# A change to a kernel

A Trainium2 kernel in raw Bass. Each change is traced through the code before it is run; then its result is given, and at the end why.

## The inputs

From the reference program:

~~~python
D_MODEL = 1024
BATCH = 1
SEQ = 1024
DEPTH = 1
CHUNK = 64
HEAD_DIM = 64
N_BRANCH = 4
BRANCH_WIDTH = D_MODEL // N_BRANCH
CONV_WIDTH = 3
SC_WIDTH = BRANCH_WIDTH
SB_HEADS = BRANCH_WIDTH // HEAD_DIM
SB_WIDTH = SB_HEADS * HEAD_DIM
SB_BLOCK = 128
RW_HEADS = BRANCH_WIDTH // HEAD_DIM
RW_WIDTH = RW_HEADS * HEAD_DIM
RW_DECAY_LORA = 64
RW_A_LORA = 64
RW_GATE_LORA = 128
RW_GN_EPS = 64e-5
RW_DECAY_SCALE = math.exp(-0.5)
SG_GROUPS = 4
SG_WIDTH = BRANCH_WIDTH
SG_GROUP_WIDTH = SG_WIDTH // SG_GROUPS
SG_CHUNK = 128
D_FF = ((8 * D_MODEL // 3 + 127) // 128) * 128
RMS_EPS = 1e-6
LN_EPS = 1e-5
SC_OFF = 0
SB_OFF = SC_OFF + 3 * SC_WIDTH
RW_OFF = SB_OFF + 3 * SB_WIDTH
RW_COLS = 3 * RW_WIDTH + RW_DECAY_LORA + RW_A_LORA + RW_GATE_LORA
SG_OFF = RW_OFF + RW_COLS
GATE_OFF = SG_OFF + 2 * SG_WIDTH
IN_COLS = GATE_OFF + N_BRANCH * D_MODEL
D_MIX = D_MODEL
A_HEAD_DIM = 64
A_HEADS = (D_MIX // 2) // A_HEAD_DIM
A_WIDTH = A_HEADS * A_HEAD_DIM
BLOCK = 128
B_HEADS = 8
def setup_inputs(seed=0):
    out = dict(first_inputs(seed))
    for name, value in second_inputs(seed + 1).items():
        if name != "x":
            out[name + "_2"] = value
    return out
def setup_inputs(seed=0):
    import zlib
    import numpy as np
    out = dict(_drawn_inputs(seed))
    spreads = {}
    factors = {'gate_b': 3.707,
     'rw_w2': 4.082,
     'rw_a0': 7.69,
     'rw_k_k': 8.0,
     'rw_k_a': 6.841,
     'rw_gn_g': 7.526,
     'rw_gn_b': 8.0,
     'sg_ln_g': 8.0,
     'sg_ln_b': 8.0,
     'sg_b': 6.434,
     'ffn_norm_g': 2.807,
     'rel_bias_2': 8.0,
     'norm_gain_2': 6.438,
     'a_q_gain_2': 8.0,
     'a_k_gain_2': 8.0,
     'q_c_gain_2': 8.0,
     'kv_c_gain_2': 8.0,
     'qn_gain_2': 8.0,
     'qr_gain_2': 8.0,
     'kn_gain_2': 8.0,
     'kr_gain_2': 8.0}
    for name, (base, spread) in spreads.items():
        noise = np.random.default_rng([zlib.crc32(name.encode()), seed]).standard_normal(out[name].shape)
        drawn = base * np.exp(spread * noise) if base else spread * noise
        out[name] = jnp.asarray(drawn.astype(out[name].dtype))
    for name, factor in factors.items():
        out[name] = (out[name] * factor).astype(out[name].dtype)
    return out
~~~

## The kernel

This version passes the check below. Parts that the changes do not touch are left out, as marked.

~~~python
import math
from contextlib import ExitStack
import numpy as np
import concourse.bass as bass
from concourse import mybir
P = 128
T = 1024
D = 1024
KT = D // P
HALF = 512
NB = T // P
BW = 256
# ... lines 13 to 49 left out
T_BR = 56
# ... lines 51 to 60 left out
P_BR = 56
P_WO = P_BR + 32
# ... lines 63 to 76 left out
def outs_through(t):
    if t < T_BR:
        return t + 1
    if t < T_WO:
        return P_BR + MERGE_ORDER.index((t - T_BR, 3)) + 1
# ... lines 82 to 108 left out
def block_dmas(t):
    if T_BR <= t < T_WO or t == T_IN2 + IN2_ORDER.index(19) or t == T_UQ:
# ... lines 111 to 121 left out
MERGE_ORDER = [(0, 0), (0, 1), (1, 0), (1, 1), (0, 2), (1, 2), (0, 3), (1, 3)] + \
    [(d, n) for d in range(2, KT) for n in range(4)]
def merge_adds(q):
    return sum(n > 0 for _, n in MERGE_ORDER[:q + 1])
PRM_DMAS = 15 + 6 + 2
PAR_DMAS = 2 + 6
SEMS = (
# ... lines 129 to 137 left out
    "rk_post1", "rk_chain", "rk_local", "rk_state", "rk_y", "rk_y_sb", "rk_yc", "rk_yc_sb", "rk_yc_sq", "rk_var",
# ... lines 139 to 148 left out
def hybrid_layers(nc, x, mix_norm_g, w_in, gate_b, sc_conv_w, sc_out, sb_out, rw_mu, rw_w0, rw_w2,
# ... lines 150 to 157 left out
    with ExitStack() as ctx:
        base = [-(-nc.sbuf_base // 32) * 32]
        def at(name, shape, dtype, offset):
            return nc.alloc_sbuf_tensor_at(name, shape, dtype, offset=offset)
# ... lines 162 to 191 left out
        X0 = base[0]
        x_t = at("x_t", [P, KT, T], F32, X0)
        W0 = X0 + 32768
# ... lines 195 to 197 left out
        H0 = W0 + 24576
        h_hi = at("h_hi", [P, KT, T], FR, H0)
        h_lo = at("h_lo", [P, KT, T], FR, H0 + 32768)
        A0 = H0 + 65536
        K = 1024
        sg_stats = at("sg_stats", [P, P], F32, A0 + 66 * K)
        x_tok = at("x_tok", [P, NB, D], F32, A0)
        squares = at("squares", [P, 2, T], F32, A0 + 40 * K)
        mix_row = at("mix_row", [KT, P], F32, A0 + 64 * K)
        tok_ss = small[:, 96:104]
        tok_rs = small[:, 104:112]
        prm = at("prm", [P, 3, P], F32, A0 + 32 * K)
        sg_w_raw = at("sg_w_raw", [P, 4, P], F32, A0 + 36 * K)
        y_a = at("y_a", [P, BT, T], F32, A0)
        y_d = at("y_d", [P, BT, T], F32, A0 + 8 * K)
        q_sb = at("q_sb", [P, BT, T], F32, A0 + 16 * K)
        k_sb = at("k_sb", [P, BT, T], F32, A0 + 24 * K)
        v_sb = at("v_sb", [P, NB, BW], F32, A0 + 32 * K)
        y_b = at("y_b", [P, BT, T], F32, A0 + 40 * K)
        y_c = at("y_c", [P, BT, T], F32, A0 + 48 * K)
        zr = at("zr", [P, 8, T], F32, X0)
        sc_c = at("sc_c", [P, BT, T], F32, A0 + 48 * K)
        sc_cx = at("sc_cx", [P, BT, T], F32, A0 + 56 * K)
        vt_sb = at("vt_sb", [P, BT, T], F32, A0 + 56 * K)
        vt_sg = at("vt_sg", [P, BT, T], F32, A0 + 56 * K)
        v_sg = at("v_sg", [P, NB, BW], F32, A0 + 40 * K)
        w_sg = at("w_sg", [P, 4, P], F32, A0 + 64 * K)
        sg_bias_t = at("sg_bias_t", [P, BT, P], F32, A0 + 66 * K + 512)
        gate_out = at("gate_out", [P, 2, T], F32, A0 + 56 * K)
        sb_sig = at("sb_sig", [P, 2, 2, T], F32, X0)
        sb_keep = at("sb_keep", [P, 2, T], F32, X0 + 16 * K)
        sb_run = at("sb_run", [P, 2, T], F32, X0 + 24 * K)
        sb_pt = at("sb_pt", [P, 2 * NB, P], F32, A0 + 48 * K)
        rk_kk = at("rk_kk", [P, T], F32, A0 + 16 * K)
        rk_l = at("rk_l", [P, T], F32, A0 + 20 * K)
        rk_lx = at("rk_lx", [P, T], F32, A0 + 24 * K)
        rk_e = [at(f"rk_e{ft}", [P, T], F32, A0 + o * K) for ft, o in enumerate((28, 56))]
        rk_f = [at(f"rk_f{ft}", [P, T], F32, A0 + o * K) for ft, o in enumerate((32, 60))]
        rk_a = [at(f"rk_a{ft}", [P, T], F32, A0 + o * K) for ft, o in enumerate((36, 52))]
        rk_b = [at(f"rk_b{ft}", [P, T], F32, A0 + o * K) for ft, o in enumerate((48, 64))]
        rk_vb = [zr[:, 6, :], rk_lx[:, :]]
        tok = [NB, P]
        blocks = [2, NB, C]
        a_tok = [at(f"a_tok{ft}", [P] + tok, F32, H0 + o * K) for ft, o in enumerate((0, 52))]
        b_tok = [at(f"b_tok{ft}", [P] + tok, F32, H0 + o * K) for ft, o in enumerate((4, 56))]
        k_tok = [at(f"k_tok{ft}", [P] + tok, F32, H0 + o * K) for ft, o in enumerate((8, 60))]
        v_tok = [at(f"v_tok{ft}", [P] + tok, F32, o) for ft, o in enumerate((H0 + 12 * K, A0 + 28 * K))]
        m_t = at("m_t", [P] + blocks, F32, H0 + 16 * K)
        inv = at("inv", [P] + blocks, F32, H0 + 20 * K)
        m_lv = [at(f"m_lv{z}", [P] + blocks, F32, H0 + (24 + 4 * z) * K) for z in range(2)]
        m_p = at("m_p", [P] + blocks, F32, H0 + 32 * K)
        inv_t = [at(f"inv_t{ft}", [P] + blocks, F32, o) for ft, o in enumerate((H0 + 36 * K, A0 + 16 * K))]
        n_t = [at(f"n_t{ft}", [P] + blocks, F32, o) for ft, o in enumerate((H0 + 40 * K, A0 + 20 * K))]
        rk_t = [at(f"rk_t{ft}", [P] + blocks, F32, o) for ft, o in enumerate((H0 + 44 * K, X0 + 16 * K))]
        rb_t = [at(f"rb_t{ft}", [P] + blocks, F32, o) for ft, o in enumerate((H0 + 48 * K, A0 + 32 * K))]
        nv = [at(f"nv{ft}", [P] + blocks, F32, A0 + o * K) for ft, o in enumerate((36, 52))]
        xa = [at(f"xa{ft}", [P] + blocks, F32, A0 + o * K) for ft, o in enumerate((48, 64))]
        xnv = [at(f"xnv{ft}", [P] + blocks, F32, X0 + o * K) for ft, o in enumerate((8, 12))]
        s_step = [at(f"s_step{ft}", [P, 2, NB, C], F32, A0 + o * K) for ft, o in enumerate((56, 60))]
        s_all = at("s_all", [P, NCH, 2, C], F32, H0 + 24 * K)
        y_sb = [zr[:, ft, :] for ft in range(2)]
        yc = [zr[:, 2 + ft, :] for ft in range(2)]
        yc_sq = [zr[:, 4 + ft, :] for ft in range(2)]
        y_rstd = [at(f"y_rstd{ft}", [P, T], F32, H0 + (28, 44)[ft] * K) for ft in range(2)]
        y_hi = [at(f"y_hi{j}", [P, T], FR, H0 + o * K) for j, o in enumerate((0, 36, 16, 20, 4, 8, 28, 44))]
        y_lo = [at(f"y_lo{j}", [P, T], FR, o * K + (A0 if j < 4 else H0))
                for j, o in enumerate((0, 4, 8, 12, 12, 24, 48, 56))]
# ... lines 265 to 270 stand in the diff
        m_lo = at("m_lo", [P, KT, T], FR, A0 + 32 * K)
        x_back = at("x_back", [P, 2, T], F32, H0 + 56 * K)
        x_mid = at("x_mid", [P, KT, T], F32, A0)
        hid = at("hid", [P, 4, T], F32, A0 + 32 * K)
        g_hi = at("g_hi", [P, 2, T], FR, X0)
        g_lo = at("g_lo", [P, 2, T], FR, X0 + 8 * K)
        q_2 = at("q_2", [P, 4, T], F32, X0)
        k_2 = at("k_2", [P, 4, T], F32, X0 + 16 * K)
        v_2 = at("v_2", [P, NB, 512], F32, A0)
        z_a = at("z_a", [P, 4, T], F32, A0 + 16 * K)
        vt_2 = at("vt_2", [P, 4, T], F32, A0 + 32 * K)
        z_b = at("z_b", [P, 4, T], F32, A0 + 32 * K)
        c_q = at("c_q", [P, 2, T], F32, A0 + 48 * K)
        c_kv = at("c_kv", [P, T], F32, A0 + 56 * K)
        k_rope = at("k_rope", [P, T], F32, A0 + 60 * K)
        nsq = at("nsq", [P, T], F32, A0 + 64 * K)
        nrt = at("nrt", [P, T], F32, A0 + 44 * K)
        sum_0 = ones_row
        sum_1 = at("sum_1", [P, T], F32, A0 + 44 * K)
        in_scale = ones_row
        fin_gain = small[:, 72:80]
        fin_weight = small[:, 88:96]
        mid_sq = at("mid_sq", [P, T], F32, A0 + 64 * K)
        end_sq = at("end_sq", [P, 4, T], F32, X0 + 16 * K)
        pos_i = at("pos_i", [P, T], I32, A0 + 32 * K)
        ang = at("ang", [P, T], F32, A0 + 36 * K)
        turns = at("turns", [P, T], F32, A0 + 40 * K)
        table_0 = w_raw
        table = at("table", [P, 2, 2, T], F32, H0 + 48 * K)
        buckets = at("buckets", [33, 1152], F32, A0 + 56 * K)
        bias_vec = at("bias_vec", [HEADS_A, 1152], F32, A0 + 48 * K)
        att_s = at("att_s", [P, 4, 2, T], F32, H0)
        att_pt = at("att_pt", [P, 2, 2 * NB, P], F32, H0 + 32 * K)
        cq_hi = at("cq_hi", [P, 2, T], FR, H0 + 20 * K)
        cq_lo = at("cq_lo", [P, 2, T], FR, H0 + 28 * K)
        ckv_hi = at("ckv_hi", [P, 1, T], FR, A0 + 64 * K)
        ckv_lo = at("ckv_lo", [P, 1, T], FR, A0 + 56 * K)
        hsq = at("hsq", [P, 2, T], F32, H0)
        hrt = at("hrt", [P, 2, T], F32, H0 + 8 * K)
        rope_tmp = at("rope_tmp", [P, T], F32, H0 + 16 * K)
        k_tmp = at("k_tmp", [P, T], F32, A0 + 64 * K)
        q_rope = at("q_rope", [P, 2, T], F32, H0 + 36 * K)
        k_tile = at("k_tile", [P, 4, 2, T], F32, X0)
        q_tile = [at(f"q_tile{j}", [P, 2, T], F32, o + 8 * K * (j % 2))
                  for j, o in enumerate((H0 + 48 * K, H0 + 48 * K, A0 + 48 * K, A0 + 48 * K))]
        v_b = at("v_b", [P, NB, 512], F32, A0)
        causal = ones_row
        mix_hi = at("mix_hi", [P, KT, T], FR, X0)
        mix_lo = at("mix_lo", [P, KT, T], FR, A0 + 16 * K)
        x_back2 = at("x_back2", [P, 2, T], F32, H0)
        x_out = at("x_out", [P, 2, T], F32, H0 + 8 * K)
        out_tok = at("out_tok", [P, 2, NB, P], F32, H0 + 16 * K)
        gp = ctx.enter_context(nc.psum_tensor("gp", [P, 2, T], F32))
        sm = ctx.enter_context(nc.psum_tensor("sm", [P, 4, HALF], F32))
        s = {name: ctx.enter_context(nc.semaphore(name)) for name in SEMS}
        block = ctx.enter_context(nc.Block())
        def x_landed(n):
            return s[("x_in0", "x_in1", "x_back0", "x_back1")[n // 2]]
        def pcol(name, n=0):
            c = ROWS[name] + n
            return col[:, c:c + 1]
        def raw_block(slot, k, a=0, b=None):
            n = 1024 // k
            return w_raw[:, slot, 0:k * n].rearrange("p (k c) -> p k c", k=k)[:, :, a:b]
        def weight_dmas(t):
            def tile(w, c, n=P):
                return w[:, c:c + n].rearrange("(k p) c -> p k c", p=P)
            z = t % 2
            if t < T_BR:
                n = IN_ORDER[t] if t < T_GATE else 24 + t - T_GATE if t < T_RW else 12 + RW_ORDER[t - T_RW]
                return [(raw_block(z, 8), tile(w_in[0], P * n))]
            if t < T_WO:
                return [(w_raw[:, z, 256 * n:256 * n + 256].rearrange("p (k c) -> p k c", k=2),
                         tile(w[0], P * (t - T_BR)))
                        for n, w in enumerate((sc_out, sg_out, sb_out, rw_out))]
            if t < T_FFN:
                return [(raw_block(z, 8), tile(w_o[0], P * (t - T_WO)))]
            if t < T_IN2:
                kind, a, *half = ffn_block(t)
                if kind == "up":
                    return [(raw_block(z, 8), tile(w_up[0], a))]
                return [(raw_block(z, 2), tile(w_down[0][P * a:P * a + 2 * P], HALF * half[0], HALF))]
            if t < T_UKV:
                n = IN2_ORDER[t - T_IN2]
                if n == 19:
                    return [(raw_block(z, 8, 32 * r, 32 * r + 32), tile(w_in_2[0], 19 * P, 32))
                            for r in range(4)]
                c = P * n if n < 19 else 19 * P + 32 + P * (n - 20)
                return [(raw_block(z, 8), tile(w_in_2[0], c))]
            if t == T_UKV:
                heads = w_ukv_2[0].rearrange("p (h c) -> p h c", c=P)
                return [(w_raw[:, z, HALF * n:HALF * n + HALF].rearrange("p (h c) -> p h c", c=C),
                         heads[:, :, C * n:C * n + C]) for n in range(2)]
            if t < T_OUT:
                def heads(k, h, n, a, b):
                    return w_uq_2[0][P * k:P * k + P].rearrange("p (h c) -> p h c", c=DQK)[:, h:h + n, a:b]
                def place(k, a, b, c):
                    return w_raw[:, z, 384 * k + a:384 * k + b].rearrange("p (h c) -> p h c", c=c)
                if t == T_UQ:
                    return ([(place(k, 0, 256, 32), heads(k, 0, 8, C, DQK)) for k in range(2)]
                            + [(place(k, 256, 384, C), heads(k, 0, 2, 0, C)) for k in range(2)])
                return [(place(k, 0, 384, C), heads(k, 2, 6, 0, C)) for k in range(2)]
            return [(raw_block(z, 8), tile(w_out_2[0], P * (t - T_OUT)))]
        class Waits:
            def __init__(self, eng, own):
                self.eng, self.own, self.seen = eng, own, {}
            def __call__(self, name, n=1):
                self.seen[name] = self.seen.get(name, 0) + n
                self.eng.wait_ge(s[name], self.seen[name])
            def after(self, ins):
                ins.then_inc(s[self.own], 1)
                self(self.own)
        def x_square(e, k):
            if e == 0:
                return (cos_t if k % 2 else mid_sq)[:, :]
            return end_sq[:, k % 4, :]
        def x_total(e):
            return (sum_0, sum_1, sum_2)[e][:, :]
        def x_scale(e):
            return (up_scale, in_scale, fin_scale)[e][:, :]
        def slot(p):
            if P_FFN <= p < P_IN2 and p % 4 >= 2:
                return sm[:, 2 * (p % 2):2 * (p % 2) + 2, :].rearrange("p a b -> p (a b)")
            if P_BR <= p < P_BR + EARLY:
# ... lines 395 to 400 stand in the diff
            return sm[:, ch % 2, :].rearrange("p (f u c) -> p f u c", f=2, u=4)[:, :, u, :]
        def slot_frees(p):
            return frees_before(p - 2 if P_FFN + 2 <= p < P_IN2 else p)
        def bank(b):
            if b < 4:
                return sm[:, b, :]
            return gp[:, (b - 4) // 2, HALF * (b % 2):HALF * (b % 2) + HALF]
        PAIRS = 2 * NB
        def sb_chunks(m):
            before = sum(n // 4 + 1 for n in range(m))
            return [(c, before + c) for c in range(m // 4 + 1)]
        def sb_blocks(m, c):
            return [2 * k + hh for k in range(2 * c, min(2 * c + 2, m // 2 + 1)) for hh in range(2)]
        def sb_pieces(step):
            starts = [(m, step - SB_START[m]) for m in range(PAIRS)]
            turns = [(m, step - SB_START[m + 1]) for m in range(PAIRS)]
            return ([(m, c - 1) for m, c in turns if 1 <= c <= m // 4 + 1],
                    [(m, c) for m, c in turns if 0 <= c <= m // 4],
                    [(m, c) for m, c in starts if 0 <= c <= m // 8])
        def sb_scores_through(m, c):
            return sum(2 * (n // 8 + 1) for n in range(m)) + 2 * (c + 1)
        def at_unit(u):
            return u // 8 % 4, BLOCK_ORDER[u % 8]
        def at_chunks(u):
            before = sum(BLOCK_ORDER[n] // 2 + 1 for n in range(u % 8))
            first = PAIR_CHUNKS * (u // 8) + before
            return [(c, first + c) for c in range(at_unit(u)[1] // 2 + 1)]
        def at_blocks(u, c):
            return [2 * k + hh for k in range(2 * c, min(2 * c + 2, at_unit(u)[1] + 1)) for hh in range(2)]
        def in_tile(n):
            return (c_q[:, n, :] if n < 2 else c_kv[:, :] if n == 2 else k_rope[:, :] if n == 3
                    else q_2[:, n - 4, :] if n < 8 else k_2[:, n - 8, :] if n < 12 else vt_2[:, n - 12, :])
        def raw_tile(kind, j):
            return (k_tile[:, j, 0, :] if kind == "k" else q_rope[:, j, :] if kind == "r" else q_tile[j][:, 0, :])
        def at_o_place():
            return gp[:, 1, HALF:HALF + P]
        def at_share_place():
            return gp[:, 1, HALF + P:HALF + 2 * P]
        def at_small(kind, u, hh=None):
            c = 96 + 8 * kind + 2 * (u % 4)
            return small[:, c:c + 2] if hh is None else small[:, c + hh:c + hh + 1]
        @block.sync
        def _(sp):
            wait = Waits(sp, None)
            def load_weights(t):
                if t >= 2:
                    sp.wait_ge(s["w_split"], t - 1)
                for dst, src in weight_dmas(t):
                    sp.dma_start(dst, src).then_inc(s[f"w_loaded{t % 2}"], 16)
            sp.dma_start(mix_row[:, :], mix_norm_g[0].rearrange("(t p) -> t p", p=P)).then_inc(s["x_in0"], 16)
            for tt in range(NB):
                sp.dma_start(x_tok[:, tt, :], x[0, P * tt:P * tt + P, :]).then_inc(x_landed(tt), 16)
            load_weights(0)
            wait("prm_clear")
            rows = [("gate_b", gate_b[0]), ("sc_w", sc_conv_w[0]),
                    ("mu", rw_mu[0]), ("w0", rw_w0[0]), ("a0", rw_a0[0]), ("k_k", rw_k_k[0]),
                    ("k_a", rw_k_a[0]), ("r_k", rw_r_k[0]), ("gn_g", rw_gn_g[0]), ("gn_b", rw_gn_b[0]), ("ffn_g", ffn_norm_g[0]),
                    ("fin_g", final_norm_g), ("g2", norm_gain_2[0]), ("q_c", q_c_gain_2[0]),
                    ("kv_c", kv_c_gain_2[0])]
            for name, a in rows:
                if name == "sc_w":
                    src = a.rearrange("w (t p) -> (w t) p", p=P)
                elif name == "r_k":
                    src = a.rearrange("(t h) p -> t (h p)", h=2)
                else:
                    src = a.rearrange("(t p) -> t p", p=P)
                r = ROWS[name]
                sp.dma_start(prm[r:r + src.shape[0], 0, :], src).then_inc(s["prm_in"], 16)
            for name, a in (("a_q", a_q_gain_2[0]), ("a_k", a_k_gain_2[0]), ("qn", qn_gain_2[0]), ("kn", kn_gain_2[0]),
                            ("qr", qr_gain_2[0]), ("kr", kr_gain_2[0])):
                r, n = ROWS[name], P // a.shape[0]
                sp.dma_start(prm[r:r + 1, 0, :].rearrange("o (n p) -> o n p", n=n),
                             a.rearrange("(o n p) -> o n p", o=1, n=1).to_broadcast([1, n, P // n])) \
                    .then_inc(s["prm_in"], 16)
            sp.dma_start(rel_rows[0:32, :], rel_bias_2).then_inc(s["rel_in"], 16)
            sp.dma_start(buckets[:, :], bucket_table).then_inc(s["rel_in"], 16)
            sp.dma_start(freq[:, :], rope_freq).then_inc(s["par_in"], 16)
            taps = ffn_conv_w[0].rearrange("w (t p) -> (w t) p", p=P)
            sp.dma_start(prm[:, 1, :], taps[0:P]).then_inc(s["prm_in"], 16)
            sp.dma_start(prm[0:4, 2, :], taps[P:P + 4]).then_inc(s["prm_in"], 16)
            for n, a in enumerate((sg_ln_g[0], sg_ln_b[0])):
                sp.dma_start(row_g[:, n, :], a.partition_broadcast(P)).then_inc(s["par_in"], 16)
            sp.dma_start(lora[0:64, 0, :], rw_w2[0]).then_inc(s["par_in"], 16)
            sp.dma_start(lora[64:128, 0, :], rw_a2[0]).then_inc(s["par_in"], 16)
            sp.dma_start(lora[:, 1, :], rw_g2[0]).then_inc(s["par_in"], 16)
            sp.dma_start(sg_bias[:, :], sg_b[0]).then_inc(s["par_in"], 16)
            sp.dma_start(sg_w_raw[:, :, :], sg_w[0].rearrange("g t s -> t g s")).then_inc(s["par_in"], 16)
            load_weights(1)
            wait("x_turned", 2 * NB)
            sp.dma_start(x_spill, x_t[:, :, :]).then_inc(s["x_out"], 16)
            for t in range(2, T_GATE + 2):
                load_weights(t)
                if t == 4:
                    wait("bias_rows")
                    sp.dma_start(bias_spill, bias_vec[:, :]).then_inc(s["bias_out"], 16)
            for g in range(32):
                load_weights(T_GATE + 2 + g)
                sp.wait_ge(s["gate_ready"], g + 1)
                sp.dma_start(gates_spill[g], gate_out[:, g % 2, :]).then_inc(s[f"gate_stored{g % 2}"], 16)
            for t in range(T_RW + 2, T_BR + 2):
# ... lines 501 to 509 stand in the diff
            sp.wait_ge(s["rk_post"], 3)
            load_gate(0, 0)
            load_gate(0, 1)
# ... lines 513 to 529 stand in the diff
                if d >= 2:
                    p = P_WO + d - 2
                    sp.wait_ge(s[f"p_free{p % 2}"], frees_before(p) + 1)
                sp.dma_start(x_back[:, d % 2, :], x_spill[:, d, :]).then_inc(s[f"x_back{d % 2}"], 16)
                load_weights(T_WO + 2 + d)
            load_weights(T_FFN + 2)
            load_weights(T_FFN + 3)
            with sp.Fori(0, FT // 2 - 1) as i:
                for u in range(6):
                    sp.wait_ge(s["w_split"], 6 * i + (T_FFN + 3 + u))
                    kind, a, *half = ffn_block(T_FFN + 4 + u)
                    if kind == "up":
                        dst, src = raw_block(u % 2, 8), w_up[0][:, bass.ds(2 * P * i + a, P)]
                    else:
                        c = HALF * half[0]
                        dst, src = raw_block(u % 2, 2), w_down[0][bass.ds(2 * P * i + P * a, 2 * P), c:c + HALF]
                    sp.dma_start(dst, src.rearrange("(k p) c -> p k c", p=P)).then_inc(s[f"w_loaded{u % 2}"], 16)
            for t in range(T_IN2 - 2, T_IN2 + 2):
                load_weights(t)
            for t in range(T_IN2 + 2, T_UKV):
                load_weights(t)
                if t == T_IN2 + 12:
                    sp.wait_ge(s["x_normed"], KT)
                    sp.dma_start(x_spill, x_mid[:, :, :]).then_inc(s["x_out"], 16)
                if t == T_IN2 + 3:
                    sp.dma_start(pos_i[:, :], positions_2[0].partition_broadcast(P)).then_inc(s["pos_in"], 16)
            def load_table(j, dst):
                for hh in range(2):
                    skew = bass.AP(tensor=bias_spill.tensor, offset=1152 * (2 * j + hh), ap=[[1, P], [1, T]])
                    sp.dma_start(dst[:, hh, :], skew).then_inc(s[f"table_in{j % 3}"], 16)
            sp.wait_ge(s["bias_out"], 16)
            sp.wait_ge(s["w_split"], T_UKV)
            load_table(0, table_0)
            sp.wait_ge(s["p_ready"], P_LATENT)
            load_table(1, table[:, 0])
            load_table(2, table[:, 1])
            sp.wait_ge(s["at_s"], 2 * NB)
            load_weights(T_UKV)
            load_weights(T_UQ)
            sp.wait_ge(s["at_s"], 4 * NB)
            load_table(3, table[:, 0])
            load_weights(T_UQ + 1)
            load_weights(T_OUT)
            load_weights(T_OUT + 1)
            for d in range(KT):
                if d == 0:
                    sp.wait_ge(s["at_o"], 2 * UNITS)
                else:
                    wait("out_taken")
                if d >= 2:
                    p = P_OUT + d - 2
                    sp.wait_ge(s[f"p_free{p % 2}"], frees_before(p) + 1)
                if d + 2 < KT:
                    load_weights(T_OUT + 2 + d)
                sp.dma_start(x_back2[:, d % 2, :], x_spill[:, d, :]).then_inc(s[f"x_back{d % 2}"], 16)
                if d:
                    sp.dma_start(out[0][:, P * (d - 1):P * d].rearrange("(n p) c -> p n c", p=P),
                                 out_tok[:, (d - 1) % 2]).then_inc(s[f"stored{(d - 1) % 2}"], 16)
            wait("out_taken")
            d = KT
            sp.dma_start(out[0][:, P * (d - 1):P * d].rearrange("(n p) c -> p n c", p=P),
                         out_tok[:, (d - 1) % 2]).then_inc(s[f"stored{(d - 1) % 2}"], 16)
            for z in range(2):
                sp.wait_ge(s[f"stored{z}"], 16 * KT // 2)
        @block.gpsimd
        def _(pool):
# ... lines 596 to 612 left out
            def split_weights(t):
# ... lines 614 to 617 left out
                if T_BR < t <= T_WO:
# ... lines 619 to 660 left out
                    ins = pool.affine_select(out=diag, in_=diag, pattern=[[0, 2], [-1, P]], compare_op=ALU.is_gt,
                                             fill=fill, base=0, channel_multiplier=1)
                ins.then_inc(s["sb_cut"], 1)
            for t in range(4, T_GATE + 1):
                split_weights(t)
            for g in range(32):
                split_weights(T_GATE + 1 + g)
                for step in (2 * g, 2 * g + 1):
                    for m, c in sb_pieces(step)[2]:
                        if c == m // 8:
                            sb_cut(m)
            for t in range(T_RW + 1, T_BR + 1):
                split_weights(t)
            def split_branch(n, y):
                for ft in range(2):
                    j = 2 * n + ft
                    if j == 3:
                        pool.wait_ge(s["rk_post"], 7)
                    wait.after(pool.tensor_copy(y_hi[j][:, :], y[:, ft, :]))
                    pool.tensor_tensor(y_lo[j][:, :], y[:, ft, :], y_hi[j][:, :].bitcast(F32), ALU.subtract) \
                        .then_inc(s["y_split"], 1)
            def rk_levels(ft):
                pool.wait_ge(s["rk_m"], ft + 1)
                for n in range(1, 6):
                    z = 5 * ft + n
                    if z == 10:
                        pool.wait_ge(s["sc_done"], 1)
                        pool.wait_ge(s["rk_post"], 3)
                        split_branch(0, y_a)
                    if n == 2:
                        pool.wait_ge(s["rk_p"], 2 * (z - 1) - 1)
                    elif n > 2:
                        pool.wait_ge(s["rk_p"], 2 * (z - 2))
                    pool.tensor_tensor(m_lv[n % 2][:, :, :, :].rearrange("p h u c -> p (h u) c"),
                                       m_t[:, :, :, :].rearrange("p h u c -> p (h u) c"),
                                       masks[:, 3 + n, :].unsqueeze(1).to_broadcast([P, NCH, C]),
                                       ALU.mult).then_inc(s["rk_lv"], 1)
            rk_levels(0)
            pool.wait_ge(s["rk_tok_t"], 7)
            for ft in range(2):
                ends = small[:, 32 + 16 * ft:48 + 16 * ft].rearrange("p (u q) -> p q u", q=2)
                for q in range(2):
                    ins = pool.tensor_tensor(s_step[ft][:, q], masks[:, 0, :].unsqueeze(1).to_broadcast([P, NB, C]),
                                             ends[:, q].unsqueeze(2).to_broadcast([P, NB, C]), ALU.mult)
                ins.then_inc(s["rk_diag"], 1)
            rk_levels(1)
            pool.wait_ge(s["rk_lv"], 10)
            pool.wait_ge(s["sg_done"], 4)
            split_branch(1, y_d)
            split_weights(T_BR + 1)
            for q, (d, n) in enumerate(MERGE_ORDER):
                if q == EARLY:
                    pool.wait_ge(s["rk_y"], 1)
                    split_branch(2, y_b)
                if n == 0:
                    if d >= 2:
                        split_weights(T_BR + d + 1)
                    continue
                p = P_BR + q
                pool.wait_ge(s[f"p_free{p % 2}"], frees_before(p) + 1)
                if n == 1:
                    pool.wait_ge(s[f"p_free{(p - 1) % 2}"], frees_before(p - 1) + 1)
                else:
# ... lines 724 to 730 stand in the diff
            quads = quad_ones[:, :].rearrange("p (b c) -> p b c", b=4)
            select(quads, [[-32, 4], [0, 32]], 0, 1)
            select(quads, [[32, 4], [0, 32]], 31, -1)
            wait.after(pool.memset(rope_turn[:, :], 0.0))
            turn = rope_turn[:, :].rearrange("p (b h c) -> p b h c", b=4, h=2)
            select(turn[:, :, 1, :], [[-32, 4], [-1, 16]], 0, 1, ALU.not_equal, 1.0)
            select(turn[:, :, 0, :], [[-32, 4], [-1, 16]], -16, 1, ALU.not_equal, -1.0)
            pool.drain().then_inc(s["quads"], 1)
            def accumulate(e, k):
                pool.wait_ge(s["square"], KT * e + k + 1)
                if k == 1:
                    pool.wait_ge(s["square_used"], e)
                else:
                    pool.wait_ge(s["x_acc"], 6 * e + k - 1)
                pool.tensor_tensor(x_total(e), x_square(e, 0) if k == 1 else x_total(e), x_square(e, k), ALU.add) \
                    .then_inc(s["x_acc"], 1)
            for d in range(KT):
                split_weights(T_WO + 2 + d)
                if 1 <= d < KT - 1:
                    accumulate(0, d)
            for t in range(T_FFN + 2, T_IN2 + 1):
                split_weights(t)
            for k in range(1, 4):
                accumulate(1, k)
            split_weights(T_IN2 + 1)
            pool.wait_ge(s["h_split"], 4 * KT)
            for k in range(4, 7):
                accumulate(1, k)
            for n in range(4):
                split_weights(T_IN2 + 2 + n)
                for k in ((1,), (2,), (3, 4), (5, 6))[n]:
                    accumulate(2, k)
            for t in range(T_IN2 + 6, T_UQ + 1):
                split_weights(t)
            pool.wait_ge(s["at_s"], 2 * UNITS)
            pool.wait_ge(s["w_split"], T_UQ + 1)
            def k_roped(hh, rows):
                pool.tensor_copy(k_tile[rows, :, hh, :],
                                 k_rope[rows, :].unsqueeze(1).to_broadcast([32, 4, T])).then_inc(s["tiles"], 1)
            k_roped(1, slice(32, C))
            pool.wait_ge(s["tiles"], 1)
            pool.memset(k_tile[0:32, :, 1, :], 0.0).then_inc(s["tiles"], 1)
            pool.wait_ge(s["q_split"], 2)
            for j in range(3):
                pool.wait_ge(s["tiles"], 2 + j)
                pool.memset(q_tile[j][0:32, 1, :], 0.0).then_inc(s["tiles"], 1)
            split_weights(T_UQ + 1)
            pool.wait_ge(s["w_split"], T_UQ + 2)
            pool.wait_ge(s["tiles"], 5)
            pool.wait_ge(s["n2_q"], 11 + 4)
            k_roped(0, slice(C, C + 32))
            pool.wait_ge(s["tiles"], 6)
            pool.memset(q_tile[3][0:32, 1, :], 0.0).then_inc(s["tiles"], 1)
            pool.wait_ge(s["tiles"], 7)
            wait.after(pool.memset(causal[:, :], 0.0))
            pool.affine_select(out=causal[:, :], in_=causal[:, :], pattern=[[-1, T]], compare_op=ALU.is_ge,
                               fill=-NEG, base=T - P, channel_multiplier=1).then_inc(s["causal"], 1)
            def split_mix(n):
                k = MIX_ORDER[n]
                z = (z_a, z_b)[k // 4][:, k % 4, :]
                pool.tensor_copy(mix_hi[:, n, :], z).then_inc(s["mix_high"], 1)
                pool.wait_ge(s["mix_high"], n + 1)
# ... lines 793 to 803 left out
        def _(pe):
# ... lines 805 to 1030 left out
            def rk_mats_m(ft):
                pe.wait_ge(s["rk_prep"], ft + 1)
                rk_products(ft, 2, rk_b[ft], rk_a[ft])
                if ft == 0:
                    pe.wait_ge(s["p_free1"], frees_before(P_BR))
# ... lines 1036 to 1038 left out
            def rk_mats_rest(ft):
# ... lines 1040 to 1043 left out
                if ft == 0:
                    pe.wait_ge(s["p_free0"], frees_before(P_BR))
# ... lines 1046 to 1124 left out
            def merge(d, n, halves=(0, 1)):
                t, q = T_BR + d, MERGE_ORDER.index((d, n))
                p = P_BR + q
# ... lines 1128 to 1211 left out
            for ft in range(2):
                pe.wait_ge(s["rk_y_sb"], ft + 1)
                if ft == 1:
                    p = P_BR + EARLY - 1
                    pe.wait_ge(s[f"p_free{p % 2}"], frees_before(p) + 1)
                head_sum(y_sb[ft], 2 * ft, "rk_yc", center)
            for ft in range(2):
# ... lines 1219 to 1221 left out
                head_sum(yc_sq[ft], 2 * ft, "rk_var")
# ... lines 1223 to 1227 left out
            for d, n in MERGE_ORDER[EARLY + 2:]:
# ... lines 1229 to 1448 left out
        def _(act):
# ... lines 1450 to 1565 left out
            rk_block(1)
            square(0)
            for z in range(2):
                act.wait_ge(s[f"gate_stored{z}"], 16 * 16)
            sigmoids(0)
            rk_block(2)
            sigmoids(1)
            logs_and_exps()
            decays(0)
            rk_block(3)
            inverse_norm(0)
            rk_block(4)
            square(1)
            decays(1)
            rk_block(5)
            inverse_norm(1)
            rk_block(6)
            rk_block(7)
            act.wait_ge(s["p_free1"], frees_before(P_BR))
            act.activation(zr[:, 7, :], zr[:, 7, :], ACT.Sigmoid).then_inc(s["rk_xg"], 1)
            logs_and_exps()
            def tokens_0(n):
                act.wait_ge(s["rk_tok_t"], n + 1)
                ft, kind = divmod(n, 4)
                act.copy((a_tok, b_tok, k_tok, v_tok)[kind][ft][:, :, :],
                         gp[:, 1, :].rearrange("p (u c) -> p u c", u=NB)).then_inc(s["rk_tok0"], 1)
            def post_0(n, dst, z):
                act.wait_ge(s["rk_post"], n)
                act.copy(dst[:, :, :, :].rearrange("p h u c -> p (h u c)"), gp[:, z, :]).then_inc(s["rk_post0"], 1)
            for z in range(10):
                for hh in range(2):
                    act.wait_ge(s["rk_p"], 2 * z + hh + 1)
                    act.copy(m_p[:, hh], bank(hh).rearrange("p (u c) -> p u c", u=NB)).then_inc(s["rk_m_p"], 1)
                if z < 4:
                    tokens_0(2 * z)
                elif z == 5:
                    post_0(1, nv[0], 1)
                elif z == 6:
                    post_0(3, xnv[0], 1)
                elif z == 8:
                    post_0(6, nv[1], 1)
            post_0(8, xnv[1], 0)
            def high_weights(t):
                act.wait_ge(s[f"w_loaded{t % 2}"], loaded_value(t))
                act.wait_ge(s["p_ready"], outs_through(t - 2))
                act.copy(w_hi[:, t % 2, :], w_raw[:, t % 2, :]).then_inc(s["w_high"], 1)
            high_weights(T_BR + 1)
            act.wait_ge(s["rk_y"], 1)
            for ft in range(2):
                act.copy(y_sb[ft].rearrange("p (u q c) -> p q u c", q=2, c=C),
                         gp[:, ft, :].rearrange("p (q u c) -> p q u c", q=2, c=C)).then_inc(s["rk_y_sb"], 1)
            for ft in range(2):
                act.wait_ge(s["rk_yc"], ft + 1)
                act.activation(yc_sq[ft], sm[:, 2 * ft:2 * ft + 2, :].rearrange("p a b -> p (a b)"), ACT.Square) \
                    .then_inc(s["rk_yc_sq"], 1)
            for ft in range(2):
                act.wait_ge(s["rk_var"], ft + 1)
                act.activation(y_rstd[ft][:, :], sm[:, 2 * ft:2 * ft + 2, :].rearrange("p a b -> p (a b)"),
                               ACT.Ln, bias=GN_EPS, scale=1.0 / C).then_inc(s["rk_var_ln"], 1)
                act.wait_ge(s["rk_var_ln"], ft + 1)
                act.activation(y_rstd[ft][:, :], y_rstd[ft][:, :], ACT.Exp, scale=-0.5).then_inc(s["rk_rstd"], 1)
            for ft in range(2):
# ... lines 1628 to 1635 stand in the diff
            act.wait_ge(s["cols"], 3)
            wait.after(act.activation(fin_weight, fin_weight, ACT.Ln))
            wait.after(act.activation(fin_weight, fin_weight, ACT.Exp, scale=0.5))
            for d in range(KT):
                p = P_WO + d
                act.wait_ge(s[f"p_free{p % 2}"], frees_before(p) + 1)
                x_high(d, pcol("ffn_g", d))
                x_squared(0, d)
            x_rooted(0)
            def taps(tap, j, i):
                return col[:, bass.ds(2 * i + (ROWS["conv"] + 2 * FT * tap + 2 + j), 1)]
            def first_tap(i, buf, j, p):
                act.wait_ge(s["scaled"], 4 * i + (5 + buf))
                act.activation(hid[:, buf, :], slot(p), ACT.Copy, scale=taps(2, j, i)) \
                    .then_inc(s["c_first"], 1)
            def gate_silu(i, buf, p):
                act.wait_ge(s[f"p_free{p % 2}"], 6 * i + (frees_before(p) + 1))
                act.activation(hid[:, buf, :], hid[:, buf, :], ACT.Silu).then_inc(s["silu"], 1)
            def g_high(i, k):
                act.wait_ge(s["g_raw"], 2 * i + (3 + k))
                act.copy(g_hi[:, k, :], hid[:, 2 * k + 1, :]).then_inc(s["g_high"], 1)
            for n in range(4):
                if n in (1, 3):
                    gate_silu(-1, n - 1, P_FFN + 12 + n - 1)
                first_tap(-1, n, (0, FT, 1, FT + 1)[n], P_FFN + 12 + n)
                if n in (1, 3):
                    g_high(-1, n // 2)
            p0 = P_FFN + 4
            with act.Fori(0, FT // 2 - 1) as i:
                for u in range(6):
                    if u == 0:
                        first_tap(i, 0, 0, p0)
                    elif u == 1:
                        gate_silu(i, 0, p0)
                    elif u == 3:
                        act.wait_ge(s["g_split"], 2 * i + 2)
                        first_tap(i, 1, FT, p0 + 9)
                        g_high(i, 0)
                    elif u == 4:
                        first_tap(i, 2, 1, p0 + 10)
                    elif u == 5:
                        gate_silu(i, 2, p0 + 10)
                        first_tap(i, 3, FT + 1, p0 + 11)
                        g_high(i, 1)
            logs_and_exps()
            for d in range(KT):
                p = P_IN2 - KT + d
                act.wait_ge(s[f"p_free{p % 2}"], frees_before(p) + 1)
                x_high(d, fin_gain[:, d:d + 1])
                x_squared(1, d)
            x_rooted(1)
            for k in range(2):
                x_squared(2, k)
            def root_of(dst, src, n, sem):
                wait.after(act.activation(dst, src, ACT.Ln, bias=RMS_EPS, scale=1.0 / n))
                act.activation(dst, dst, ACT.Exp, scale=-0.5).then_inc(s[sem], 1)
            def pair(z):
                return sm[:, 2 * z:2 * z + 2, :].rearrange("p a b -> p (a b)")
            for n in range(24):
                p = P_IN2 + n
                if n == 16:
                    act.wait_ge(s["x_out"], 32)
# ... lines 1698 to 1779 left out
        def _(dve):
# ... lines 1781 to 1864 left out
            for n in range(2):
                t = IN_ORDER.index(4 + n)
# ... lines 1867 to 2036 left out
            def gate_product(q):
                d, n = MERGE_ORDER[q]
                if d >= 2 and n == 0:
                    wait("m_split")
                p = P_BR + q
# ... lines 2042 to 2338 left out
def kernel(**inputs):
# ... lines 2340 to 2344 left out
    for name in _INS + ["bucket_table", "rope_freq"]:
        a = {"bucket_table": table, "rope_freq": freq}.get(name)
        a = np.ascontiguousarray(inputs[name] if a is None else a)
# ... lines 2348 to 2353 left out
~~~

## The check

Each version is built for the chip and then run in the instruction-level simulator with its race detector on. The run must end, and the outputs must be finite and agree with the reference within bounds. A version can fail by a data race, a semaphore race, a deadlock, NaN or inf, wrong values, a read of memory that it has not written, or a refusal by the build. The simulator fills memory that was never written with NaN and refuses most reads of bytes that still belong to an earlier tile.

## Change 1, to the kernel above

~~~diff
--- before.py
+++ after.py
@@ -265,6 +265,7 @@
         gate_in = [at(f"gate_in{n}", [P, T], F32, o) for n, o in enumerate((
             A0 + 24 * K, H0 + 40 * K, A0 + 64 * K, A0 + 28 * K))]
         gate_first = at("gate_first", [P, T], F32, A0 + 36 * K)
+        gate_second = [at(f"gate_second{n}", [P, T], F32, o) for n, o in ((2, H0 + 60 * K), (3, X0 + 20 * K))]
         merged = at("merged", [P, 2, T], F32, A0 + 16 * K)
         gated = [at(f"gated{z}", [P, T], F32, H0 + o * K) for z, o in enumerate((52, 32))]
         m_hi = at("m_hi", [P, KT, T], FR, X0)
@@ -395,6 +396,8 @@
                 return sm[:, 2:4, :].rearrange("p a b -> p (a b)")
             return gp[:, p % 2, :]
         def gate_place(d, n):
+            if n >= 2 and d == 1:
+                return gate_second[n - 2]
             return gate_first if n == 0 and d < 2 else gate_in[n]
         def state_place(ch):
             u = ch // 2 % 4
@@ -501,9 +504,9 @@
                 load_weights(t)
             for z in range(2):
                 sp.wait_ge(s[f"gate_stored{z}"], 16 * 16)
-            def load_gate(d, n):
-                if d:
-                    p = P_BR + MERGE_ORDER.index((d - 1, n))
+            def load_gate(d, n, user=None):
+                if user is not None:
+                    p = P_BR + MERGE_ORDER.index((user, n))
                     sp.wait_ge(s[f"p_free{p % 2}"], frees_before(p) + 1)
                 sp.dma_start(gate_place(d, n)[:, :], gates_spill[8 * BRANCH_GATES[n] + d]) \
                     .then_inc(s[f"gate_in{n}"], 16)
@@ -513,17 +516,18 @@
             load_weights(T_BR + 2)
             sp.wait_ge(s["rk_post"], 10)
             load_gate(0, 2)
-            load_gate(1, 0)
-            load_gate(1, 1)
+            load_gate(1, 0, 0)
             sp.wait_ge(s["rk_y"], 1)
             load_gate(0, 3)
+            load_gate(1, 2)
+            load_gate(1, 1, 0)
+            sp.wait_ge(s["rk_var"], 2)
+            load_gate(1, 3)
             load_weights(T_BR + 3)
-            load_gate(1, 2)
-            load_gate(1, 3)
             sp.wait_ge(s["rk_y_done"], 2)
             for d in range(2, KT):
                 for n in range(4):
-                    load_gate(d, n)
+                    load_gate(d, n, 0 if d == 2 and n >= 2 else d - 1)
                 load_weights(T_BR + 2 + d)
             sp.wait_ge(s["p_ready"], P_WO)
             for d in range(KT):
@@ -724,7 +728,7 @@
                     pool.wait_ge(s["merge_add"], merge_adds(q - 1))
                 pool.tensor_tensor(merged[:, d % 2, :], merged[:, d % 2, :], gated[q % 2][:, :], ALU.add) \
                     .then_inc(s["merge_add"], 1)
-                if (d, n) == (0, 3):
+                if (d, n) == (1, 2):
                     split_weights(T_BR + 2)
             split_weights(T_WO + 1)
             wait.after(pool.memset(quad_ones[:, :], 1.0))
@@ -1628,8 +1632,8 @@
                 act.wait_ge(s["rk_y_done"], ft + 1)
                 act.copy(y_hi[6 + ft][:, :], y_c[:, ft, :]).then_inc(s["high"], 1)
             for d in range(KT):
-                if d:
-                    high_weights(T_BR + d + 1)
+                if d < KT - 1:
+                    high_weights(T_BR + d + 2)
                 act.wait_ge(s["merge_add"], merge_adds(MERGE_ORDER.index((d, 3))))
                 act.copy(m_hi[:, d, :], merged[:, d % 2, :]).then_inc(s["high"], 1)
             logs_and_exps()
~~~

### Trace

1. Hunks in order.
 - `gate_second`: two new 4 KiB SBUF buffers at H0+60K and X0+20K.
 - `gate_place`: (1,2) and (1,3) move there from `gate_in[2]` and `gate_in[3]`.
 - `load_gate`: the `p_free` wait now depends on `user`.
 - SP order: (1,0), then after `rk_y` the loads (0,3), (1,2), (1,1), then after `rk_var` 2 the load (1,3), then weights T_BR+3. The d≥2 loads name their user; (2,2) and (2,3) name user 0. Semaphores `gate_in0..3` are unchanged.
 - Pool: `split_weights(T_BR + 2)` moves from after (0,3) to after (1,2).
 - Act: `high_weights` moves one merge earlier, ahead of the `m_hi` copy.

2. Bytes of `gate_second[0]`, H0+60K to H0+64K. `k_tok1` sits at H0+60K with NB*P = 1024 fp32 = 4 KiB, exactly the same range. Its readers should be the token-side state matmuls. The load of (1,2) follows `sp.wait_ge(s["rk_y"], 1)`, the signal for the finished y in `gp`; matmuls complete in program order, so earlier reads of `k_tok1` are finished. The PE lines themselves are left out. `y_lo[7]` is at H0+56K to 60K, below. `gated` is at H0+52K and H0+32K, clear. `x_back` covers H0+56K to 64K, loaded after `p_ready` P_WO, which implies that early slots were freed by their products. No overlap in time appears.

3. Bytes of `gate_second[1]`, X0+20K to X0+24K. This is `zr[:, 5, :]`, so `yc_sq[1]`. It is written by Act and read by `head_sum(yc_sq[ft], 2 * ft, "rk_var")`. The load of (1,3) follows `rk_var` ≥ 2, after the second sum has read it. `rk_t1` is X0+16K to 20K, adjacent only. `m_hi[:, 5, :]` lands on the same bytes, but Act writes it after `merge_add` for (5,3), far past the product of (1,3). Closed.

4. Reuse of `gate_in[2]` and `gate_in[3]`. The holder before (2,2) is (0,2), because (1,2) lives elsewhere; user 0 is therefore the right slot wait. For (3,2) the holder is (2,2) and user is 2. `gate_in[1]` passes (0,1), (1,1), (2,1), with users 0 and 1. `gate_first` holds (0,0), then (1,0) with user 0. `gate_in[0]` first receives (2,0) with user 1, at least as late as before. Data slots are right.

5. Semaphores of those loads. Before, `load_gate(1, 2)` waited for `p_free` of the product of (0,2), which itself had to wait for the first DMA on `gate_in2`. So at most one DMA was in flight on that semaphore. Now (1,2) and (1,3) pass `user=None` and drop that wait. Does another wait put the consumption of (0,2) before the issue of (1,2)?
 - SP issues (0,2) after `rk_post` 10, then (1,2) after `rk_y` 1.
 - MERGE_ORDER is (0,0),(0,1),(1,0),(1,1),(0,2),(1,2),(0,3),(1,3). So (0,2) is q=4.
 - Pool does `if q == EARLY: wait rk_y; split_branch(2, y_b)`. Branch 2 needs that split, so no n=2 merge can complete before `rk_y`. The product of q=4 thus follows `rk_y`, while SP may already issue (1,2) on `rk_y` alone.
 Nothing on SP waits for the completion of DMA (0,2).

6. Same for `gate_in3`. SP issues (0,3) after `rk_y`, then (1,3) after `load_gate(1, 1, 0)` and `rk_var` 2. The wait for user 0 of n=1 concerns q=1, not q=6. On PE, `for d, n in MERGE_ORDER[EARLY + 2:]` comes after the `rk_var` head sums; with EARLY at 1 it begins with (1,1) and reaches (0,3) later. The product of (0,3) then comes after the event that releases (1,3). Both DMAs can be outstanding at once.

7. What can the counts do? DMA (0,2) is to bring `gate_in2` to 16 and DMA (1,2) to 32. The DVE wait is left out; a single per-branch semaphore with 16 per load makes 16 the natural value for d=0. With both in flight, say 10 increments of the first and 6 of the second give 16 while 6 engines of the first have not landed. The Trainium skill's DMA page describes exactly this: two DMAs in flight sharing a semaphore let a wait pass early, and it says completion is not FIFO per issuing engine. So issue order on SP does not close it. Taken alone, the wait for 16 can be met by different increments.

8. Could a longer chain order it? `rk_y` comes from PE after the state work, whose DVE and Act inputs have no visible reason to wait for gate (0,2). `rk_var` depends on the centring, Act squares and head sums, none reading the gate (0,3). The DVE lines are hidden; one such chain would have DVE wait on `gate_in2` before feeding `rk_y`, and on `gate_in3`, loaded only after `rk_y`, before feeding `rk_var`. The original kept one in flight on the gate semaphores, and uses parity names such as `gate_stored{z}`, `x_back{d % 2}` and `w_loaded{t % 2}` elsewhere.

9. Deadlock through the moved weight split. `split_weights(T_BR + 2)` shares parity with T_BR, whose last use is q=6. If its hidden wait asks `outs_through(T_BR)` = P_BR+7, pool after q=5 waits for PE at q=6. PE needs the slot of q=4, freed by DVE, and branch 3, made from DVE and Act work. DVE's product q=4 needs adds through q=2, q=5 through q=3, both already done. No cycle is seen. PE first needs T_BR+2 at q=8.

10. Act: d=0 calls `high_weights(T_BR + 2)`, d=6 calls T_BR+8; the same set of seven as before. For d=0 it waits for `p_ready` P_BR+7, and PE can reach q=6 without `m_hi`. For d=1 it needs weights T_BR+3, loaded by SP after `w_split` T_BR+2, satisfied by the split of T_BR+1 before the pool loop; SP's preceding `rk_var` wait is met before Act reaches here. T_BR+4 needs the split at q=5. No cycle.

11. Weighing. Addresses, slot users and weight order hold. The fault is the pair of DMAs sharing `gate_in2`, and again `gate_in3`, with the waits that separated them removed. It exists structurally on every schedule for a detector that checks order. A stale gate read would be its consequence. The forecast is a semaphore race; the remaining doubt is the unseen DVE wait.

Verdict before the run: it fails with a semaphore race (chance of passing: 10 in 100).

### Result

The version failed with a semaphore race.

~~~text
SemaphoreRace: DVE (I-15420) waits for semaphore $245 gate_in3 >= 32, which can be met by SP (I-473) (incremented it to 32) and also by SP (I-487) (incremented it to 48): on hardware the wait may pass after either.
~~~

## Trying a fix

The message says that DVE's wait for `gate_in3` >= 32 can be met by the increment to 32 or by the one to 48. Each load adds 16, so SP's I-473 is load (1,3) and I-487 is load (2,3); the wait likely guards product (1,3), q=7. `0 if d == 2 and n >= 2` lets (2,3) go once product (0,3), q=6, has freed its slot. That is right for the bytes, but orders (2,3) after neither the q=7 wait nor the landing of (1,3). A repair can order each load after the landing of its predecessor on the same semaphore. A wait inside `load_gate` also covers (1,2), (1,3) and (2,2), while restoring user 1 would undo the prefetch. Separate semaphores would need left-out DVE lines.

~~~diff
--- before.py
+++ after.py
@@ -506,4 +506,6 @@
                 sp.wait_ge(s[f"gate_stored{z}"], 16 * 16)
             def load_gate(d, n, user=None):
+                if d:
+                    sp.wait_ge(s[f"gate_in{n}"], 16 * d)
                 if user is not None:
                     p = P_BR + MERGE_ORDER.index((user, n))
~~~

Loads of one branch are issued in order of d, so 16 * d counts exactly the earlier loads. SP then issues the next load only after those have landed, so its increment is ordered after the ones that DVE's wait counts. The awaited DMAs are already issued and need no consumer, so no cycle is added. Buffers and early loads stay. The remaining risk is a byte race at `gate_second`, or a left-out line that depended on the dropped slot waits. Chance of passing: 82 in 100.

The patched version passed the check.

The patch cures the reported fault: each load with d of 1 or more waits for its predecessor on that semaphore to land. For d ≥ 3 the slot wait already implied this. It gives up the overlap of successive loads on one gate semaphore. "restoring user 1 would undo the prefetch" is too wide: it would take back the earlier slot wait of (2,2) and (2,3), but (1,2) and (1,3) would stay early. The DVE wait's place is a guess at left-out lines; the patched version was not run on a chip.

## Why change 1 failed

The rule is that an increment which a wait did not count, but could be met by instead, is safe only when ordered after that wait, or after the increments that it counted. It comes from the message's two ways to meet one wait and from the Trainium skill's DMA page: engines of a later DMA can fill the count of an earlier one. Before the change, every load with `d` of 1 or more waited for the product of `d - 1` in its branch. A chip could read a partly loaded `gate_second`.

The trace in hindsight. The forecast named the right kind of failure, but steps 5 to 7 and 11 blame the pairs (0,2)/(1,2) and (0,3)/(1,3), and the message names neither. The patched version orders those pairs too; their order without the patch rests on left-out DVE and PE lines.

Step 4 examined the real line and cleared it: "user 0 is therefore the right slot wait". That is true for the bytes only. For the count, a slot wait alone would have to name user 1 for (2,3), which is q=7. The message does not name (2,2); whether `rk_y_done` already orders it after the wait of q=5 rests on left-out DVE lines. Step 11's "Addresses, slot users and weight order hold" is too wide for the same reason.

Step 11's "exists structurally on every schedule" is not shown for the pairs it means. Steps 5 and 6 rested on hidden DVE waits. Step 8 found only that no chain is visible, and step 11 took that for the absence of one. Step 9 leaned on hidden waits, and the pass of the patched version, which keeps the moved weight split, bears out its finding of no deadlock.

To carry over. When a change gives one load of a series its own buffer but leaves the series on one semaphore, check each later load twice: against the last user of its bytes, and against the preceding count: where the later load's increment could meet that count's wait instead, the wait or its counted increments must come before the later load's increment.
